# A change to a kernel

A Trainium2 kernel in raw Bass. Each change is traced through the code before it is run; then its result is given, and at the end why.

## The inputs

From the reference program:

~~~python
D_MODEL = 1024
BATCH = 1
SEQ = 512
DEPTH = 2
HEAD_DIM = 64
NSA_HEADS = 8
NSA_KV_GROUPS = 2
NSA_HPG = NSA_HEADS // NSA_KV_GROUPS
CMP_LEN = 32
CMP_STRIDE = 16
CMP_HIDDEN = 256
SEL_BLOCK = 64
SEL_TOPK = 16
WINDOW = 512
NSA_QBLOCK = 64
FORCE_BONUS = 1e4
GLA_HEADS = 4
GLA_DK = 32
GLA_DV = 64
GLA_RANK = 16
GLA_TAU = 16.0
GLA_CHUNK = 64
SG_GROUPS = 4
SG_CH = 64
SG_CHUNK = 128
NSA_W = NSA_HEADS * HEAD_DIM
GLA_W = GLA_HEADS * GLA_DV
SG_W = SG_GROUPS * SG_CH
D_MIX = NSA_W + GLA_W + SG_W
KV_W = NSA_KV_GROUPS * HEAD_DIM
IN_SIZES = (NSA_W, KV_W, KV_W, KV_W, KV_W, KV_W, KV_W, NSA_HEADS * 3,
            GLA_HEADS * GLA_DK, GLA_HEADS * GLA_DK, GLA_W, GLA_RANK, GLA_W, 2 * SG_W)
D_IN = sum(IN_SIZES)
D_FF = -(-8 * D_MODEL // (3 * 256)) * 256
ROPE_THETA = 10000.0
NORM_EPS = 1e-6
DEPTH_2 = 1
GRID_W = 64
CTX_LEN = 256
Q_BLOCK = 128
DIFF_HEADS = 4
DIFF_V_DIM = 2 * HEAD_DIM
DIFF_WIDTH = DIFF_HEADS * DIFF_V_DIM
GQA_Q_HEADS = 8
GQA_KV_HEADS = 2
def setup_inputs(seed=0):
    out = dict(first_inputs(seed))
    for name, value in second_inputs(seed + 1).items():
        if name != "x":
            out[name + "_2"] = value
    return out
def setup_inputs(seed=0):
    import zlib
    import numpy as np
    out = dict(_drawn_inputs(seed))
    spreads = {}
    factors = {'attn_norm': 4.719,
     'cmp_pos_k': 8.0,
     'cmp_pos_v': 3.573,
     'gla_b_up': 5.949,
     'gla_norm': 8.0,
     'sg_ln_g': 8.0,
     'sg_ln_b': 8.0,
     'ffn_norm': 4.953,
     'final_norm': 2.759,
     'b_mod_2': 6.382,
     'norm1_g_2': 8.0,
     'norm2_g_2': 8.0,
     'diff_lq1_2': 8.0,
     'diff_lk1_2': 8.0,
     'diff_lq2_2': 5.757,
     'diff_lk2_2': 3.771,
     'diff_subln_g_2': 8.0,
     'gqa_q_norm_g_2': 8.0,
     'gqa_k_norm_g_2': 8.0,
     'peer_wq_2': 3.835,
     'peer_subkeys_2': 3.808,
     'peer_u_2': 4.279,
     'peer_v_2': 3.805,
     'final_norm_g_2': 2.838}
    for name, (base, spread) in spreads.items():
        noise = np.random.default_rng([zlib.crc32(name.encode()), seed]).standard_normal(out[name].shape)
        drawn = base * np.exp(spread * noise) if base else spread * noise
        out[name] = __import__('jax').numpy.asarray(drawn.astype(out[name].dtype))
    for name, factor in factors.items():
        out[name] = (out[name] * factor).astype(out[name].dtype)
    return out
~~~

## The kernel

This version passes the check below. Parts that the changes do not touch are left out, as marked.

~~~python
import itertools
from contextlib import ExitStack
import numpy as np
import concourse.bass as bass
from concourse import mybir
F32 = mybir.dt.float32
F32R = mybir.dt.float32r
BF16 = mybir.dt.bfloat16
U32 = mybir.dt.uint32
ALU = mybir.AluOpType
ACT = mybir.ActivationFunctionType
AX_X = mybir.AxisListType.X
# ... lines 13 to 15 left out
S = 512
# ... lines 17 to 22 left out
NC_BLK = (S - 32) // 16 + 1
# ... lines 24 to 39 left out
def sbuf(nc, shape, dt):
    return nc.sbuf_tensor(f"sbuf{next(NAMES)}", shape, dt)
def psum(nc, shape, dt):
    return nc.psum_tensor(f"psum{next(NAMES)}", shape, dt)
class Sems:
    def __init__(self, nc, ctx):
        self.nc, self.ctx = nc, ctx
    def one(self, name, credit=0):
        handle = self.ctx.enter_context(self.nc.semaphore(f"{name}_{next(NAMES)}"))
# ... lines 49 to 152 left out
def turn_and_project(nc, C, weight, src, x, gate=None, up=None):
    with ExitStack() as ctx:
# ... lines 155 to 161 left out
        turned, highs, lows, high_done, low_done, mm_done, added = [sem.one(x) for x in (
            "turned", "highs_made", "lows_made", "high_done", "low_done", "mm_done", "added")]
# ... lines 164 to 173 left out
        def _(pe):
# ... lines 175 to 180 left out
            for m in range(KT):
                s = m % 2
                pe.wait_ge(low_done, m + 1)
                if m >= 2:
                    pe.wait_ge(added, m - 1)
# ... lines 186 to 189 left out
        def _(act):
# ... lines 191 to 200 left out
            for m in range(1, KT):
                heighten(m)
                if up is not None and m >= 3:
                    act.wait_ge(added, m - 2)
                    up.norm.scalar(act, x, m - 3)
            if up is not None:
                up.first_high(act)
                for m in range(KT - 3, KT - 1):
                    act.wait_ge(added, m + 1)
                    up.norm.scalar(act, x, m)
        @block.vector
        def _(dve):
# ... lines 213 to 222 left out
            for m in range(KT):
# ... lines 224 to 227 left out
                nc.vector.scalar_tensor_tensor(x[:, m, :], acc[:, m % 2, :], by, x[:, m, :], ALU.mult, ALU.add
                                               ).then_inc(added, 1)
# ... lines 230 to 235 left out
def down_and_modulation(nc, C, A, l, w, w_landed, w_high, w_low, x_high, x_low, x, ring, mod):
# ... lines 237 to 240 left out
    with ExitStack() as ctx:
# ... lines 242 to 245 left out
        high_done, low_done, mm_done, added = [sem.one(x) for x in ("high_done", "low_done", "mm_done", "added")]
# ... lines 247 to 268 left out
        def _(pe):
# ... lines 270 to 277 left out
            for m in range(KT):
                s = m % 2
                if m >= 2:
                    pe.wait_ge(added, m - 1)
# ... lines 282 to 297 left out
        def _(dve):
# ... lines 299 to 319 left out
            for m in range(KT):
# ... lines 321 to 325 left out
                nc.vector.tensor_tensor(x[:, m, :], acc[:, m % 2, :], x[:, m, :], ALU.add).then_inc(added, 1)
# ... lines 327 to 329 left out
class LateNorm:
    def __init__(self, nc, ctx, C, gain_src, squares, high, low):
        self.nc, self.C, self.gain_src, self.squares, self.high, self.low = nc, C, gain_src, squares, high, low
        sem = Sems(nc, ctx)
        self.gain, self.inv = [ctx.enter_context(sbuf(nc, x, F32)) for x in ([P, KT], [P, S])]
        self.gain_landed, self.highs, self.lows, self.squared, self.summed, self.total_made, self.rooted, self.inverted = [
            sem.one(x) for x in ("gain_landed", "highs_made", "lows_made", "squared", "summed", "total_made", "rooted", "inverted")]
# ... lines 337 to 371 left out
class FeedForward:
    def __init__(self, nc, ctx, weight, norm, w_high, w_low):
        assert FT % 2 == 0
        self.nc, self.weight, self.norm, self.w_high, self.w_low = nc, weight, norm, w_high, w_low
        sem = Sems(nc, ctx)
        self.w = ctx.enter_context(sbuf(nc, [P, 2, KT * P], F32))
        self.w_landed, self.high_done = sem.two("w_landed"), sem.two("high_done")
        self.low_done, self.mm_done = sem.two("low_done", 1), sem.two("mm_done", 1)
# ... lines 380 to 397 left out
    def run(self, x, prod, a_high, a_low, load_next):
# ... lines 399 to 401 left out
        with ExitStack() as ctx:
# ... lines 403 to 445 left out
                    split_next(0)
                    act.wait_ge(scaled[s], p + 1)
                    nc.scalar.activation(sig[:, s, :], sig[:, s, :], ACT.Silu).then_inc(gated[s], 1)
                    split_next(1)
                norm.scalar(act, x, KT - 1)
                norm.take_root(act, prod[:, 1, :], total[:, :])
                ahead(act, self.high, gate)
            @block.vector
            def _(dve):
                def multiply(p, s, split_next):
                    split_next(0)
                    dve.wait_ge(mm_done[0], 2 * p + s + 2)
                    dve.wait_ge(product[s], p + 1)
                    nc.vector.tensor_tensor(sig[:, s, :], acc[:, 2 * s, :], inv[:, :], ALU.mult).then_inc(scaled[s], 1)
                    split_next(1)
                    dve.wait_ge(kept[s], p + 1)
                    dve.wait_ge(gated[s], p + 1)
                    nc.vector.tensor_tensor(prod[:, s, :], sig[:, s, :], inv[:, :], ALU.mult).then_inc(scaled_gate[s], 1)
                    dve.wait_ge(scaled_gate[s], p + 1)
                    dve.wait_ge(mm_done[1], 2 * p + s + 2)
                    nc.vector.tensor_tensor(prod[:, s, :], prod[:, s, :], acc[:, 2 * s + 1, :],
                                            ALU.mult).then_inc(product[s], 1)
                    dve.wait_ge(product[s], p + 2)
                    nc.vector.tensor_copy(a_high[:, 2 * p + s, :], prod[:, s, :]).then_inc(rounded, 1)
                    dve.wait_ge(rounded, 2 * p + s + 1)
                    nc.vector.tensor_tensor(a_low[:, 2 * p + s, :], prod[:, s, :], a_high[:, 2 * p + s, :].bitcast(F32),
                                            ALU.subtract).then_inc(kept[s], 1)
                norm.vector(dve, x, KT - 1)
                norm.invert(dve, prod[:, 1, :])
# ... lines 475 to 482 stand in the diff
        self.kw = [min(P, keys - j * P) for j in range(self.kt)]
        self.q0 = [j * P if kind == "causal" else 0 for j in range(self.kt)]
        if kind == "small":
            self.pieces = [("small", None)]
        elif kind == "causal":
            self.pieces = [("row", t) for t in range(ST)]
        else:
            self.pieces = [("row", 0), ("row", 1), ("tails", 0), ("row", 2), ("row", 3), ("tails", 2)]
    def blocks(self, t):
        return t + 1 if self.kind == "causal" else self.kt
def running(counts):
    return [0] + list(itertools.accumulate(counts))
class Rows:
    def __init__(self, tiles, high, low, n):
        self.tiles, self.high, self.low, self.n = tiles, high, low, n
        self.results, self.used = len(tiles), len(tiles) * KT * P
    def loads(self, w):
        return [(w[:, m * KT * P:(m + 1) * KT * P], tile[0]) for m, tile in enumerate(self.tiles)]
    def finish(self, m):
        return self.tiles[m][1]
class Cols:
    def __init__(self, weight, width, dst, high, low, n):
        self.weight, self.width, self.dst, self.high, self.low, self.n = weight, width, dst, high, low, n
        self.each = min(S // width, n // P)
        self.results, self.used = n // P // self.each, KT * width
    def loads(self, w):
        return [(w[:, 0:self.used].rearrange("p (k c) -> p k c", k=KT), self.weight.rearrange("(k p) c -> p k c", p=P))]
    def finish(self, m):
        return "plain"
class Projection:
    Z = 4
    def __init__(self, nc, ctx, C, units, tables=(None, None, None), tables_landed=None, tables_need=0):
        self.nc, self.C, self.units = nc, C, units
        self.cos, self.sin, self.rot = tables
        self.tables_landed, self.tables_need = tables_landed, tables_need
        self.w = ctx.enter_context(sbuf(nc, [P, 2, max(x.used for x in units)], F32))
        self.w_landed = Sems(nc, ctx).two("w_landed")
        self.need, loaded = [], [0, 0]
        for u, unit in enumerate(units):
            loaded[u % 2] += len(unit.loads(self.w[:, u % 2, :]))
            self.need.append(16 * loaded[u % 2])
# ... lines 524 to 526 left out
    def run(self, front=None, late=None, x=None, x_landed=None, load_ahead=None):
# ... lines 528 to 531 left out
        res0 = running([unit.results for unit in units])
        how = [units[u].finish(m) for u, m in results]
        norms, ropes = running(["norm" in x for x in how]), running(["rope" in x for x in how])
# ... lines 535 to 771 left out
                    for k in range(KT):
                        late.add(dve, k)
                for r in range(R + 2):
                    if r < R and first(r) and results[r][0] + 1 < U and (r or late is None):
                        lower(results[r][0] + 1)
                    if late is not None and r == 1:
                        late.invert(dve, root_row[:, :])
                        dve.wait_ge(late.inverted, 1)
                    if late is not None and 1 <= r <= by_rows:
                        scale(r - 1)
                    if front is not None:
                        front.vector(dve, r, total, late)
                    if 1 <= r < R + 1 and "norm" in how[r - 1]:
                        normalise(r - 1)
                    if r >= 2 and "rope" in how[r - 2]:
                        rotate(r - 2)
def warm_up(nc, C, bank):
    for _ in range(WARM):
        nc.tensor.matmul(bank[:, :], C.ident_r[:, :], C.ident_r[:, :].unsqueeze(1).to_broadcast([P, S // P, P]),
                         start=True, stop=True)
def attention(nc, C, items, q_src, k_src, v_src, n_q, n_k, n_v, keypad, dv, out, gates=None, own_mask=None, lam=None,
              subln=None, side=None):
    N = len(items)
    wide = dv == P
    HALVES = 2 if wide else 1
    NT = ST // HALVES
    W = dv + 1
    KTM = max(x.kt for x in items)
    RING, LEAD = 3 if side else 4, 2
    piece0 = running([len(x.pieces) for x in items])
    block0 = running([x.kt for x in items])
    qs_by = running([x.first_q for x in items])
# ... lines 804 to 811 stand in the diff
        q_in, k_in = sb([P, RING, S]), sb([P, RING, keypad])
        q_twice, q_low = sb([P, n_q, S], F32R), sb([HD + 1, n_q, S], F32R)
        k_both, k_one = sb([P, n_k, keypad], F32R), sb([HD + 1, n_k, keypad], F32R)
        v = sb([P, n_v, KTM, W])
        prob = sb([P, 2, KTM, S])
        rowmax, top = sb([P, 4, 2, ST]), sb([P, 4, ST])
        minus = sb([P, 4, ST], F32R)
        floor, rden, factor = sb([P, 2, ST]), sb([P, 2, ST]), sb([P, 2, ST])
        part = sb([P, 2, NT, dv])
        if wide:
            gain, squares = sb([P, P]), sb([P, ST, P])
            ssq, root, rms = sb([P, N // 2, ST]), sb([P, N // 2, ST]), sb([P, N // 2, ST])
        scores = ctx.enter_context(psum(nc, [P, 2, S], F32))
        shifted = ctx.enter_context(psum(nc, [P, 2, S], F32))
        summed = ctx.enter_context(psum(nc, [P, 3 if wide else SUMS + 1, S], F32))
        if not wide:
            sums_sb = sb([W, SUMS, S])
        row = ctx.enter_context(psum(nc, [P, S], F32))
        q_landed, k_landed = [[sem.one(f"{n}_landed{r}") for r in range(RING)] for n in "qk"]
        v_landed = [sem.one(f"v_landed{r}") for r in range(n_v)]
        (q_high, q_lowered, k_high, k_lowered, scores_made, max_read, minus_made, row_made, row_placed, shifted_made,
         exp_read, pv_done, pv_half, ones_set, floored, inverted, factored, taken, added, top_made, gain_landed,
         squared, rooted, scaled, sums_copied, sums_turned) = [
            sem.one(x) for x in (
                "q_high", "q_lowered", "k_high", "k_lowered", "scores_made", "max_read", "minus_made", "row_made",
                "row_placed", "shifted_made", "exp_read", "pv_done", "pv_half", "ones_set", "floored", "inverted",
                "factored", "taken", "added", "top_made", "gain_landed", "squared", "rooted", "scaled", "sums_copied", "sums_turned")]
        block = ctx.enter_context(nc.Block())
        def result(i, u):
            tiles = slice(u * NT, (u + 1) * NT)
            at = (i // 2 if wide else items[i].q) * dv
            return out[:, tiles, at:at + dv]
        @block.sync
        def _(sp):
            for i in range(N):
                x = items[i]
                if x.first_k:
# ... lines 849 to 851 left out
                    for half in range(2):
                        sp.dma_start(k_in[half * HD:(half + 1) * HD, r, 0:x.pad], k_src(x.k)).then_inc(k_landed[r], 16)
                if x.first_q:
# ... lines 855 to 857 left out
                    for half in range(2):
                        sp.dma_start(q_in[half * HD:(half + 1) * HD, r, :], q_src(x.q)).then_inc(q_landed[r], 16)
                if x.first_v:
                    at = v[0:x.keys, x.v, 0, 0:dv] if x.keys < P else v[:, x.v, 0:x.kt, 0:dv]
# ... lines 862 to 864 left out
                if i == 0 and wide:
                    sp.dma_start(gain[:, :], subln.to_broadcast([P, P])).then_inc(gain_landed, 16)
        @block.tensor
        def _(pe):
            def raw(i, n):
                x = items[i]
                kind, t = x.pieces[n]
                at = piece0[i] + n
                bank = at % 2
                if n == 0:
                    pe.wait_ge(q_high, qs_by[i] + x.first_q)
                    pe.wait_ge(k_lowered, ks_by[i] + x.first_k)
# ... lines 877 to 879 left out
                if kind == "small":
                    for t in range(ST):
                        nc.tensor.matmul(scores[:, bank, t * 32:t * 32 + x.pad], qt(t), k_both[:, x.k, 0:x.pad],
                                         start=True, stop=True)
                        mm = nc.tensor.matmul(scores[:, bank, t * 32:t * 32 + x.keys], C.ident_b[:, :],
                                              own_mask[0][:, t, 0:x.keys], start=False, stop=True, skip_group_check=True)
                elif kind == "row":
                    n = (t + 1) * P if x.kind == "causal" else min(S, x.keys)
                    mm = nc.tensor.matmul(scores[:, bank, 0:n], qt(t), k_both[:, x.k, 0:n], start=True, stop=True)
                    if x.kind == "causal":
                        mm = nc.tensor.matmul(scores[:, bank, n - P:n], C.ident_b[:, :], C.mask_q[:, :],
                                              start=False, stop=True, skip_group_check=True)
                else:
                    for u in range(2):
                        w = x.keys - S
                        mm = nc.tensor.matmul(scores[:, bank, u * w:(u + 1) * w], qt(t + u), k_both[:, x.k, S:x.keys],
# ... lines 896 to 905 left out
            def shift(i, j):
                x = items[i]
                at = block0[i] + j
                if j == 0:
                    pe.wait_ge(row_placed, i + 1)
                    pe.wait_ge(q_lowered, qs_by[i] + x.first_q)
                    pe.wait_ge(k_lowered, ks_by[i] + x.first_k)
# ... lines 913 to 918 left out
                if x.kind == "causal":
                    mm = nc.tensor.matmul(shifted[:, at % 2, x.q0[j]:x.q0[j] + P], C.ident_b[:, :], C.mask_k[:, :],
                                          start=False, stop=True, skip_group_check=True)
                if x.kind == "small":
                    mm = nc.tensor.matmul(to, C.ident_b[0:x.keys, 0:x.keys], own_mask[1][0:x.keys, :],
                                          start=False, stop=True, skip_group_check=True)
                mm.then_inc(shifted_made, 1)
            def values(i, t):
                x = items[i]
                u, tt = t // NT, t % NT
                half = HALVES * i + u
                if t == 0 and x.first_v:
                    pe.wait_ge(v_landed[x.v], 16)
                if tt == 0 and half >= 3:
                    pe.wait_ge(taken, half - 2)
                pe.wait_ge(exp_read, block0[i] + x.blocks(t))
                for j in range(x.blocks(t)):
                    mm = nc.tensor.matmul(summed[:, half % 3, tt * W:(tt + 1) * W], prob[0:x.kw[j], i % 2, j, t * P:(t + 1) * P],
# ... lines 937 to 942 left out
            def sums(i, j):
                x = items[i]
                if j == 0:
                    if x.first_v:
# ... lines 947 to 963 left out
            for i in range(LEAD):
                for n in range(len(items[i].pieces)):
# ... lines 966 to 968 left out
            for i in range(N):
                x = items[i]
                ahead = [] if i + LEAD >= N else list(range(len(items[i + LEAD].pieces)))
                late = [] if i == 0 else list(range(ST if wide else items[i - 1].kt))
                for j in range(x.kt):
                    shift(i, j)
                    if j == min(1, x.kt - 1) and i + 1 < N:
# ... lines 976 to 980 left out
                    for t in late[:-(-len(late) // left)]:
                        if wide:
# ... lines 983 to 986 left out
                    if j == x.kt - 1 and not wide and i >= 2:
# ... lines 988 to 990 left out
            for t in range(ST if wide else items[-1].kt):
                if wide:
                    values(N - 1, t)
                else:
                    sums(N - 1, t)
            if not wide:
                turn_sums(N - 2)
                turn_sums(N - 1)
        @block.vector
        def _(dve):
# ... lines 1001 to 1004 left out
            def maxima(i, steps=()):
                steps = list(steps)
                x = items[i]
                if i >= 4:
                    dve.wait_ge(minus_made, i - 3)
                for n, (kind, t) in enumerate(x.pieces):
# ... lines 1011 to 1013 left out
                    if kind == "small":
                        op = nc.vector.tensor_reduce(rowmax[:, i % 4, 0, :],
                                                     scores[:, bank, 0:ST * 32].rearrange("p (t n) -> p t n", n=32)
                                                     [:, :, 0:x.keys], AX_X, ALU.max)
                    elif kind == "row":
                        n = (t + 1) * P if x.kind == "causal" else min(S, x.keys)
# ... lines 1020 to 1025 left out
                        left = len(x.pieces) - (at - piece0[i])
                        for step in steps[:len(steps) // left]:
                            side.vector(dve, step)
                        steps = steps[len(steps) // left:]
                dve.wait_ge(max_read, piece0[i + 1])
                if i >= 4:
                    dve.wait_ge(row_made, i - 3)
                if x.kind == "full":
                    nc.vector.tensor_tensor(top[:, i % 4, :], rowmax[:, i % 4, 0, :], rowmax[:, i % 4, 1, :],
                                            ALU.max).then_inc(top_made, 1)
                    dve.wait_ge(top_made, i + 1)
                    most = top[:, i % 4, :]
                else:
                    most = rowmax[:, i % 4, 0, :]
                nc.vector.tensor_scalar(minus[:, i % 4, :], most, MAX_FLOOR, -1.0, ALU.max,
                                        ALU.mult).then_inc(minus_made, 1)
            def finish(i, u):
                x = items[i]
                half = HALVES * i + u
                w = half % 2
                if not wide:
                    dve.wait_ge(sums_turned, i + 1)
                elif u == HALVES - 1:
                    dve.wait_ge(pv_done, i + 1)
                else:
                    dve.wait_ge(pv_half, i + 1)
                got = summed[:, half % 3 if wide else SUMS, 0:NT * W].rearrange("p (t d) -> p t d", d=W)
                if half >= 2:
                    dve.wait_ge(taken, half - 1)
                sums = got[:, :, dv]
                if x.kind == "small":
                    nc.vector.tensor_scalar(floor[:, w, 0:NT], sums, 1e-30, None, ALU.max).then_inc(floored, 1)
                    dve.wait_ge(floored, half + 1)
                    sums = floor[:, w, 0:NT]
                nc.vector.reciprocal(rden[:, w, 0:NT], sums).then_inc(inverted, 1)
# ... lines 1061 to 1067 stand in the diff
                elif wide and i % 2:
                    nc.vector.tensor_scalar(factor[:, w, 0:NT], rden[:, w, 0:NT], lam[:, 0:1], None,
                                            ALU.mult).then_inc(factored, 1)
                    dve.wait_ge(factored, HALVES * (i // 2) + u + 1)
                    by = factor
                to = result(i, u)
                if adds_to(i):
                    n = adds_by[i] + u
                    if n >= 2:
                        dve.wait_ge(added, n - 1)
                    to = part[:, n % 2, :, :]
                nc.vector.tensor_tensor(to, got[:, :, 0:dv], by[:, w, 0:NT].unsqueeze(2).to_broadcast([P, NT, dv]),
                                        ALU.mult).then_inc(taken, 1)
            def square(h):
                d = out[:, :, h * P:(h + 1) * P]
                dve.wait_ge(added, 2 * h + 2)
                nc.vector.tensor_tensor(squares[:, :, :], d, d, ALU.mult).then_inc(squared, 1)
                dve.wait_ge(squared, 2 * h + 1)
                nc.vector.tensor_reduce(ssq[:, h, :], squares[:, :, :], AX_X, ALU.add).then_inc(squared, 1)
            for i in range(LEAD):
                maxima(i)
            for i in range(N):
                steps = range(block0[i], block0[i + 1])
                if i + LEAD < N:
                    maxima(i + LEAD, steps)
                elif side:
                    for step in steps:
                        side.vector(dve, step)
                if wide and i:
                    for u in range(HALVES):
                        finish(i - 1, u)
                if not wide and i >= 2:
                    finish(i - 2, 0)
                if wide and i >= 3 and i % 2:
                    square((i - 3) // 2)
            if not wide:
                finish(N - 2, 0)
            for u in range(HALVES):
                finish(N - 1, u)
            if wide:
                square(N // 2 - 1)
# ... lines 1109 to 1112 left out
                for h in range(N // 2):
# ... lines 1114 to 1122 left out
        def _(act):
            def heighten(i):
                x = items[i]
                if x.first_k:
# ... lines 1127 to 1130 left out
                if x.first_q:
# ... lines 1132 to 1134 left out
            def placed(i):
                act.wait_ge(row_made, i + 1)
                nc.scalar.activation(q_low[HD:HD + 1, items[i].q, :], row[0:1, :], ACT.Copy).then_inc(row_placed, 1)
# ... lines 1138 to 1142 left out
            for i in range(min(LEAD + 1, N)):
                heighten(i)
            placed(0)
            for i in range(N):
                x = items[i]
                if side and i >= 2:
                    copy_sums(i - 2)
                for j in range(x.kt):
# ... lines 1151 to 1156 left out
                    if j == min(1, x.kt - 1) and i + 1 < N:
                        placed(i + 1)
                    if j == 0:
                        if not wide and not side and i >= 2:
                            copy_sums(i - 2)
                        if i + LEAD + 1 < N:
                            heighten(i + LEAD + 1)
                    if side:
                        side.scalar(act, block0[i] + j)
            if not wide:
                copy_sums(N - 2)
                copy_sums(N - 1)
            if wide:
                act.wait_ge(squared, N)
                nc.scalar.activation(root[:, :, :], ssq[:, :, :], ACT.Sqrt, bias=C.eps[:, 0:1],
                                     scale=1 / P).then_inc(rooted, 1)
        @block.gpsimd
        def _(pool):
            def lower(i):
                x = items[i]
                if x.first_k:
                    n, r = ks_by[i], ks_by[i] % RING
                    pool.wait_ge(k_high, n + 1)
                    nc.gpsimd.tensor_tensor(k_both[0:HD, x.k, 0:x.pad], k_in[0:HD, r, 0:x.pad],
                                            k_one[0:HD, x.k, 0:x.pad].bitcast(F32), ALU.subtract).then_inc(k_lowered, 1)
                if x.first_q:
                    n, r = qs_by[i], qs_by[i] % RING
                    pool.wait_ge(q_high, n + 1)
                    nc.gpsimd.tensor_tensor(q_low[0:HD, x.q, :], q_in[0:HD, r, :], q_twice[0:HD, x.q, :].bitcast(F32),
                                            ALU.subtract).then_inc(q_lowered, 1)
# ... lines 1187 to 1193 stand in the diff
            for i in range(min(LEAD + 1, N)):
                lower(i)
            for i in range(N):
                if i + LEAD + 1 < N:
                    lower(i + LEAD + 1)
                if side:
                    for step in range(block0[i], block0[i + 1]):
                        side.pool(pool, step)
                    if i >= LEAD and adds_to(i - LEAD):
                        add(i - LEAD, 0)
                elif adds_to(i):
                    for u in range(HALVES):
                        add(i, u)
            if side:
                for i in range(N - LEAD, N):
                    add(i, 0)
def load_and_cast(nc, moves, src_q, src_k, cmp_q, cmp_k):
    with ExitStack() as ctx:
        sem = Sems(nc, ctx)
        q, k = ctx.enter_context(sbuf(nc, [P, ST, 32], F32)), ctx.enter_context(sbuf(nc, [32, S], F32))
        landed, cast = sem.one("landed"), sem.one("cast")
        block = ctx.enter_context(nc.Block())
        @block.sync
        def _(sp):
            sp.dma_start(q[:, :, :], src_q).then_inc(landed, 16)
            sp.dma_start(k[:, :], src_k).then_inc(landed, 16)
            for (dst, src), moved in moves:
                sp.dma_start(dst, src).then_inc(moved, 16)
# ... lines 1222 to 1226 left out
class FrontWork:
    def __init__(self, nc, ctx, C, A, l, zT, w1_first, gates, rank_d, kc_d, vc_d, h_high, h_low):
        self.nc, self.C, self.A, self.l, self.zT, self.gates, self.rank_d = nc, C, A, l, zT, gates, rank_d
        self.kc_d, self.vc_d, self.h_high, self.h_low = kc_d, vc_d, h_high, h_low
        nb = NC_BLK
        sem = Sems(nc, ctx)
        sb = lambda shape, dt=F32: ctx.enter_context(sbuf(nc, shape, dt))
        self.w, self.w_high, self.w_low = sb([P, KT, 40]), sb([P, KT, 40], F32R), sb([P, KT, 40], F32R)
        self.g, self.r = sb([40, S]), sb([40, S])
        self.w1s = (w1_first, sb([P, 16, 256]))
        self.raw, self.w2s, self.poss = sb([P, 4, S]), sb([P, 2, 2, HD]), sb([P, 2, 16])
        self.blocks, self.hidt, self.hid = sb([P, 2, 16, 2 * nb]), sb([2 * nb, 2, 256]), sb([P, 4, 2 * nb])
        self.kc_cos, self.kc_sin = sb([HD, 2 * nb]), sb([HD, 2 * nb])
        self.kc, self.kcos, self.ksin = sb([HD, 2 * nb]), sb([HD, 2 * nb]), sb([HD, 2 * nb])
        self.kout, self.vc = sb([HD, 2 * nb + 1]), sb([nb, 2, HD])
        (self.small_landed, self.w1_landed, self.raw_landed, self.small_high, self.small_low, self.gates_mm, self.made,
         self.gates_turned, self.gates_taken, self.hid_mm, self.blocks_made, self.hidt_made, self.hid_turned, self.hid_made,
         self.kc_mm, self.kc_copied, self.turned, self.vc_mm, self.parts_made, self.roped, self.vc_made, self.stored) = [
            sem.one(x) for x in (
                "small_landed", "w1_landed", "raw_landed", "small_high", "small_low", "gates_mm", "made", "gates_turned",
                "gates_taken", "hid_mm", "blocks_made", "hidt_made", "hid_turned", "hid_made", "kc_mm", "kc_copied", "turned",
                "vc_mm", "parts_made", "roped", "vc_made", "stored")]
# ... lines 1249 to 1268 left out
    def last_sync(self, sp):
        nb = NC_BLK
# ... lines 1271 to 1277 left out
    def tensor(self, pe, r, banks, rot, tokens_taken):
        nc, C, nb = self.nc, self.C, NC_BLK
# ... lines 1280 to 1325 left out
    def scalar(self, act, r, banks):
        nc, nb = self.nc, NC_BLK
# ... lines 1328 to 1333 left out
        if r == 7:
            act.wait_ge(self.gates_turned, 1)
            nc.scalar.activation(self.gates[:, :, :], banks[:, 1, 0:96].rearrange("p (t c) -> p t c", t=ST),
# ... lines 1337 to 1352 left out
    def vector(self, dve, r, banks, late):
        nc, nb = self.nc, NC_BLK
# ... lines 1355 to 1380 left out
class SideBranches:
    H, DK, LEVELS = 4, 32, [1] + GLA_LEVELS
    def __init__(self, nc, ctx, C, A, l, zT, ztok, rank_d, scratch, out):
        self.nc, self.C, self.A, self.l = nc, C, A, l
        self.zT, self.ztok, self.rank_d, self.out = zT, ztok, rank_d, out
        sem = Sems(nc, ctx)
        sb = lambda shape: ctx.enter_context(sbuf(nc, shape, F32))
        self.q, self.k, self.b, self.diff, self.decay = [sb([P, S]) for _ in range(5)]
        self.qd, self.kd = sb([P, 2, self.H, S // 2]), sb([P, 2, S])
        self.rank, self.wup, self.bup, self.norm = sb([16, S]), sb([16, P]), sb([P, 1]), sb([P, HD])
        self.v, self.r = sb([P, ST, 256]), sb([P, ST, 256])
        self.near, self.mask = sb([P, ST * self.H, P]), sb([P, 8, P])
        self.osq = self.qd[:, 0, :, :].rearrange("p h s -> p (h s)")
        self.ssq, self.root, self.inv = sb([P, 16]), sb([P, 16]), sb([P, 16])
        self.mean, self.var, self.sroot, self.sinv = sb([P, ST]), sb([P, ST]), sb([P, ST]), sb([P, ST])
        self.causal, self.sbias = sb([P, P]), sb([P, 4])
        self.far = scratch[:, 0:6, :]
        self.vu = scratch[:, 0:4, :]
        self.sq = scratch[:, 4:6, :].rearrange("p a (b c) -> p (a b) c", c=256)
        self.w = scratch[:, 6, :].rearrange("p (g i) -> p g i", g=4)
        self.lng, self.lnb = scratch[:, 7, 0:256], scratch[:, 7, 256:512]
        self.bank = ctx.enter_context(psum(nc, [P, S], F32))
        self.mask_landed = sem.one("mask_landed")
        (self.zeroed, self.up_landed, self.sg_landed, self.gla_landed, self.filled, self.bank_read, self.gate_made, self.soft_made,
         self.scanned, self.diffed, self.decayed, self.factors,
         self.silu_made, self.gained, self.o_copied, self.o_squared, self.o_summed, self.o_rooted, self.o_scaled,
         self.sg_gelu, self.sg_mean, self.sg_centred, self.sg_square, self.sg_var, self.sg_rooted, self.sg_inv,
         self.sg_normed, self.sg_weights, self.side_out) = [sem.one(x) for x in (
             "zeroed", "up_landed", "sg_landed", "gla_landed", "side_filled", "side_bank_read", "gate_made", "soft_made", "scanned",
             "diffed", "decayed", "factors_made", "silu_made", "gained", "o_copied",
             "o_squared", "o_summed", "o_rooted", "o_scaled", "sg_gelu", "sg_mean", "sg_centred", "sg_square", "sg_var",
             "sg_rooted", "sg_inv", "sg_normed", "sg_weights", "side_out")]
        self.base = [3] + [8 + 6 * n for n in range(8)] + [55]
        fills = [(0, "up", 0, 0)] + [(self.base[0] + t, "level", 0, t) for t in range(ST)]
        for n in range(1, 9):
            fills += [(self.base[n] + 2 * t, "level", n, t) for t in range(2)]
        fills += [(self.base[9] + t, "level", 9, t) for t in range(4)]
        fills += [(12, "gate", 0, 0), (18, "gate", 1, 0)]
        fills += [(60 + t, "out", 0, t) for t in range(ST)]
        self.fill_at = {step: (f, what, n, t) for f, (step, what, n, t) in enumerate(sorted(fills))}
        assert len(self.fill_at) == len(fills)
        self.last_fill = {n: max(f for f, what, m, _ in self.fill_at.values() if what == "level" and m == n)
                          for n in range(len(self.LEVELS))}
        self.pairs = {8: [(0, 0, 1), (1, 2, 3)], 9: [(2, 0, 2), (3, 0, 3), (4, 1, 2), (5, 1, 3)]}
        self.pair_at = {(j, i): at for pairs in self.pairs.values() for at, j, i in pairs}
    LOADS = (2, 5, 6, 7)
    def load(self, sp, i):
# ... lines 1428 to 1433 left out
        if i == 5:
            for dst, src in ((self.vu, tokens(T_V, 512)), (self.w, A["sg_w"][l]), (self.sbias[:, :], A["sg_b"][l]),
                             (self.lng, A["sg_lng"][l].to_broadcast([P, 256])),
                             (self.lnb, A["sg_lnb"][l].to_broadcast([P, 256])), (self.causal[:, :], A["c_causal"])):
# ... lines 1438 to 1445 left out
        if step not in self.fill_at:
# ... lines 1447 to 1511 left out
        if step in self.fill_at and self.fill_at[step][1] == "out":
# ... lines 1513 to 1521 left out
        if step in self.fill_at:
# ... lines 1523 to 1616 left out
    def differences(self, dve, n):
        nc, s = self.nc, self.LEVELS[n]
        half = s // 2
# ... lines 1620 to 1626 left out
        ref = bv[:, :, half - 1:half].to_broadcast([P, S // s, half])
        nc.vector.tensor_tensor(dv[:, :, half:s], bv[:, :, half:s], ref, ALU.subtract).then_inc(self.diffed, 1)
        nc.vector.tensor_tensor(dv[:, :, 0:half], ref, bv[:, :, 0:half], ALU.subtract).then_inc(self.diffed, 1)
    def pool(self, pool, step):
# ... lines 1631 to 1636 left out
        if step == 3:
            pool.wait_ge(self.sg_landed, 96)
            nc.gpsimd.tensor_tensor(self.w, self.w, self.causal[:, :].unsqueeze(1).to_broadcast([P, 4, P]),
# ... lines 1640 to 1719 left out
class QueryPicks:
    T, Z, NEAR, KEPT = TOPK, 4, 4, 112
    def __init__(self, nc, ctx, C, A, high, low):
        self.nc, self.C, self.A, self.high, self.low = nc, C, A, high, low
        self.w = ctx.enter_context(sbuf(nc, [P, 2, 2 * KT * P], F32))
        self.w_landed = Sems(nc, ctx).two("w_landed")
# ... lines 1726 to 1729 left out
    def run(self, stream, ids, weights, iota, iota_landed):
        nc, C, A, w, T, Z, KEPT = self.nc, self.C, self.A, self.w, self.T, self.Z, self.KEPT
        with ExitStack() as ctx:
# ... lines 1733 to 1753 left out
            def _(sp):
                for h in range(PH):
                    if h >= 2:
                        sp.wait_ge(scored, h - 1)
                    for p in range(2):
                        sp.dma_start(kk[:, h % 2, p, :], A["keys"][2 * h + p]).then_inc(keys_landed[h % 2], 16)
# ... lines 1760 to 1934 left out
def peer_experts(nc, C, xT, hT, h_tok, stream, ids, weights, ut, u, v, u_in, y, x_d):
# ... lines 1936 to 1954 left out
    with ExitStack() as ctx:
# ... lines 1956 to 2040 left out
        def _(pe):
# ... lines 2042 to 2045 left out
            def gates(n):
# ... lines 2047 to 2067 left out
            def down(s):
                pe.wait_ge(w_made, s + 1)
                pe.wait_ge(v_landed[s % HELD], 16 * (s // HELD + 1))
                for t in range(ST - GT):
                    for half in range(2):
                        mm = nc.tensor.matmul(y_ps[:, 2 * t + half, :], w[:, s % 3, t * P:(t + 1) * P],
                                              v_in[:, s % HELD, half * S:(half + 1) * S], start=(s == 0), stop=(s == NKEY - 1))
                mm.then_inc(y_made, 1)
            for n in range(GROUPS):
                gates(n)
            for s in range(NKEY):
                up(s)
                if s + GROUPS < QUARTERS * GROUPS:
                    gates(s + GROUPS)
# ... lines 2082 to 2237 left out
INPUTS = dict(
# ... lines 2239 to 2246 left out
    gq_g=(P, 1), gk_g=(P, 1), wq=(2 * PH, P, D), keys=(2 * PH, P, NKEY),
    peer_ut=(NKEY, P, D), peer_u=(NKEY * NKEY, D), peer_v=(NKEY * NKEY, D),
    c_ident=(P, P), c_ones64=(P, P), c_rot=(P, P), c_rot2=(P, P), c_cos=(P, S), c_sin=(P, S), c_cos2=(P, S),
    c_sin2=(P, S), c_kcos=(HD, 2 * NC_BLK), c_ksin=(HD, 2 * NC_BLK), c_causal=(P, P), c_levels=(P, 8, P),
# ... lines 2251 to 2297 left out
def block1(nc, A, C, xT, hT, mod, keep):
# ... lines 2299 to 2302 left out
    kc_d, vc_d = dram("kc", (2, HD, NC_BLK + 1)), dram("vc", (2, NC_BLK, HD))
    gates = keep.enter_context(sbuf(nc, [P, ST, 24], F32))
# ... lines 2305 to 2307 left out
    load_and_cast(nc, [((xT[:, k, :], A["xT"][k * P:(k + 1) * P, :]), x_landed[k]) for k in range(KT)],
                  A["c_cmp_q"], A["c_cmp_k"], cmp_q, cmp_k)
    with nc.Fori(0, DEPTH) as l:
        with ExitStack() as ctx:
            heads = ctx.enter_context(sbuf(nc, [P, ST, D], F32))
            w1_first = heads[:, :, :].rearrange("p t (a c) -> p (t a) c", c=256)
            with ExitStack() as c2:
                sb = lambda shape, dt=F32: c2.enter_context(sbuf(nc, shape, dt))
                cos, sin, rot = sb([P, S]), sb([P, S]), sb([P, P])
                h_high, h_low = sb([P, KT, S], F32R), sb([P, KT, S], F32R)
                tables_landed = Sems(nc, c2).one("tables_landed")
                late = LateNorm(nc, c2, C, A["gains1"][l], hT, h_high, h_low)
                ends = [("rope", roped[at:at + P, :]) for at in (0, 128, 256, 384)]
                ends += [("plain", zT[Z_KC:Z_KC + P, :]), ("plain", zT[Z_VC:Z_VC + P, :])]
                ends += [("rope", roped[at:at + P, :]) for at in (512, 640)]
                ends += [("plain", zT[Z_GQ:Z_GQ + P, :]), ("plain", zT[Z_GK:Z_GK + P, :])]
                made = [(A["w_fm"][l][i], how, None, dst) for i, (how, dst) in enumerate(ends)]
                units = [Rows(made[i:j], h_high, h_low, S) for i, j in ((4, 5), (5, 6), (0, 2), (2, 4), (6, 8), (8, 10))]
                units += [Cols(A["w_tm"][l][:, c:c + 256], 256, ztok[:, c:c + 256], h_high, h_low, S)
                          for c in range(0, T_COLS, 256)]
                projection = Projection(nc, c2, C, units, (cos, sin, rot), tables_landed, 48)
                front = FrontWork(nc, c2, C, A, l, zT, w1_first, gates, rank_d, kc_d, vc_d, h_high, h_low)
                def load_ahead(sp):
                    late.load(sp)
                    projection.load(sp, 0)
                    projection.load(sp, 1)
                    for dst, src in ((cos, "c_cos"), (sin, "c_sin"), (rot, "c_rot")):
                        sp.dma_start(dst[:, :], A[src]).then_inc(tables_landed, 16)
                    front.load(sp)
# ... lines 2337 to 2344 stand in the diff
                return roped[krow[b] + g * HD:krow[b] + (g + 1) * HD, :] if b else kc_d[g]
            def v_src(v):
                b, g = v // 2, v % 2
                cols = slice(vcol[b] + g * HD, vcol[b] + (g + 1) * HD) if b else None
                return ztok[:, cols].rearrange("(t p) d -> p t d", p=P) if b else vc_d[g]
            attention(nc, C, items, lambda h: roped[h * HD:(h + 1) * HD, :], k_src, v_src, 8, 6, 6, S, HD, heads,
                      gates=gates, own_mask=(cmp_q, cmp_k), side=side)
            c2.close()
            down_landed = Sems(nc, ctx).one("w_down_landed")
            split = ctx.enter_context(sbuf(nc, [P, 2 * KT * S + 4 * KT * P], F32R))
            part = lambda at, *dims: split[:, at:at + dims[0] * dims[1]].rearrange("p (a b) -> p a b", a=dims[0])
            norm = LateNorm(nc, ctx, C, A["gains2"][l], hT, part(0, KT, S), part(KT * S, KT, S))
            up = FeedForward(nc, ctx, A["w_ffn"][l], norm, part(2 * KT * S, 2, KT * P),
                             part(2 * KT * S + 2 * KT * P, 2, KT * P))
            turn_and_project(nc, C, A["w_out"][l], heads, xT, up=up)
            a_high, a_low = [ctx.enter_context(sbuf(nc, [P, FT, S], F32R)) for _ in range(2)]
            free = heads[:, :, :].rearrange("p t d -> p (t d)")
            w_down, prod = free[:, 0:FT * P], free[:, FT * P:FT * P + 2 * S].rearrange("p (a s) -> p a s", a=2)
            up.run(xT, prod, a_high, a_low,
                   lambda sp: sp.dma_start(w_down, A["w_down"][l][0]).then_inc(down_landed, 16))
            down_and_modulation(nc, C, A, l, w_down, down_landed, part(0, 2, FT * P), part(2 * FT * P, 2, FT * P),
                                lambda k: a_high[:, k, :], lambda k: a_low[:, k, :], xT,
                                hT[:, :, :].rearrange("p (a k) s -> p a (k s)", a=2), mod)
        nc.all_engine_barrier()
    with ExitStack() as ctx:
        gain = ctx.enter_context(sbuf(nc, [P, KT], F32))
        rmsnorm(nc, C, xT, gain[:, :], xT, gain_src=A["gain_end"])
def block2(nc, A, C, xT, hT, mod):
    dram = lambda name, shape: nc.dram_tensor(name, shape, F32).ap()
# ... lines 2374 to 2376 left out
    with ExitStack() as ctx:
# ... lines 2378 to 2414 left out
        with ExitStack() as c2:
            mixed = c2.enter_context(sbuf(nc, [P, ST, D], F32))
            attention(nc, C, [Item(m, m, m // 2, "full", N2, True, True, m % 2 == 0) for m in range(8)],
                      lambda m: qr[m * HD:(m + 1) * HD, :], lambda m: kr[m * HD:(m + 1) * HD, :],
                      lambda v: tokens(v * P, P), 8, 8, 4, N2, P, mixed, lam=lam, subln=A["subln"])
            attention(nc, C, [Item(h, h // 4, h // 4, "full", N2, True, h % 4 == 0, h % 4 == 0) for h in range(8)],
# ... lines 2421 to 2454 left out
def constants():
# ... lines 2456 to 2460 left out
    def turned(half):
        r = np.zeros((P, P), f)
        for m in range(P):
            if m % (2 * half) < half:
                r[m + half, m] = -1
            else:
                r[m - half, m] = 1
        return r
    c["c_rot"], c["c_rot2"] = turned(32), turned(16)
    def table(pos, half):
        inv = (1.0 / (f(10000.0) ** (np.arange(half, dtype=f) / f(half)))).astype(f)
# ... lines 2472 to 2476 left out
    cos, sin = table(np.arange(NC_BLK) * 16 + 31, 32)
# ... lines 2478 to 2497 left out
def tiles(w):
    K, N = w.shape
    return np.ascontiguousarray(w.reshape(K // P, P, N // P, P).transpose(2, 1, 0, 3).reshape(N // P, P, K))
def columns(v):
    return np.ascontiguousarray(v.reshape(-1, P).T)
def laid_out(I):
# ... lines 2504 to 2514 left out
    small = cat((1280, 24), (1816, 16))
    a["w_small"] = small.reshape(DEPTH, KT, P, 40).transpose(0, 2, 1, 3)
# ... lines 2517 to 2541 left out
    a["keys"] = I["peer_subkeys_2"][0].reshape(2 * PH, NKEY, P).transpose(0, 2, 1)
# ... lines 2543 to 2546 left out
def kernel(**inputs):
# ... lines 2548 to 2550 left out
    arrays = laid_out({n: np.asarray(v) for n, v in inputs.items()})
    args = {}
    for n, shape in INPUTS.items():
        assert arrays[n].shape == tuple(shape), (n, arrays[n].shape, shape)
        args[n] = nc.dram_tensor(n, shape, F32, kind="ExternalInput").ap()
    out = nc.dram_tensor("out_x", (D, S), F32, kind="ExternalOutput").ap()
# ... lines 2557 to 2559 left out
~~~

## The check

Each version is built for the chip and then run in the instruction-level simulator with its race detector on. The run must end, and the outputs must be finite and agree with the reference within bounds. A version can fail by a data race, a semaphore race, a deadlock, NaN or inf, wrong values, a read of memory that it has not written, or a refusal by the build. The simulator fills memory that was never written with NaN and refuses most reads of bytes that still belong to an earlier tile. The race detector takes semaphore waits and drains, with what follows from them, as order. Queue order serves between TensorE's matmuls and transposes, except in the row-tile case below; on another engine it does not order a compute instruction's write after an earlier compute instruction's read, whatever the distance. It also counts as data races, when nothing orders them, two engines on one PSUM bank and 32-partition quadrant, reads included; two matmuls from different row tiles of one tiling mode into one bank and quadrant; and two Pool instructions in which different Q7 cores both read or both write the same 16 partitions, the cores being counted from each operand's start partition. A wait on an engine's compute instruction covers its earlier compute instructions. Most reads of SBUF or PSUM bytes last written under another tensor's name are refused, padding included.

## Change 1, to the kernel above

~~~diff
--- before.py
+++ after.py
@@ -475,8 +475,8 @@
                 dve.wait_ge(norm.inverted, 1)
                 ahead(dve, self.lower, multiply)
 class Item:
-    def __init__(self, q, k, v, kind, keys, first_q=False, first_k=False, first_v=False):
-        self.q, self.k, self.v, self.kind, self.keys = q, k, v, kind, keys
+    def __init__(self, q, k, v, kind, keys, first_q=False, first_k=False, first_v=False, branch=0):
+        self.q, self.k, self.v, self.kind, self.keys, self.branch = q, k, v, kind, keys, branch
         self.first_q, self.first_k, self.first_v = first_q, first_k, first_v
         self.kt = (keys + P - 1) // P
         self.pad = keys + keys % 2
@@ -804,8 +804,9 @@
     ks_by = running([x.first_k for x in items])
     SUMS = 1 if side else 2
     def adds_to(i):
-        return (gates is not None and i >= n_q) or (wide and i % 2 == 1)
+        return (gates is not None and not items[i].first_q) or (wide and i % 2 == 1)
     adds_by = running([HALVES * adds_to(i) for i in range(N)])
+    earlier_add = [next((j for j in reversed(range(i)) if adds_to(j) and items[j].q == items[i].q), None) for i in range(N)]
     with ExitStack() as ctx:
         sem = Sems(nc, ctx)
         sb = lambda shape, dt=F32: ctx.enter_context(sbuf(nc, shape, dt))
@@ -1061,7 +1062,7 @@
                 dve.wait_ge(inverted, half + 1)
                 by = rden
                 if gates is not None:
-                    nc.vector.tensor_tensor(factor[:, w, :], rden[:, w, :], gates[:, :, 3 * x.q + i // n_q],
+                    nc.vector.tensor_tensor(factor[:, w, :], rden[:, w, :], gates[:, :, 3 * x.q + x.branch],
                                             ALU.mult).then_inc(factored, 1)
                     dve.wait_ge(factored, i + 1)
                     by = factor
@@ -1187,7 +1188,9 @@
             def add(i, u):
                 n = adds_by[i] + u
                 pool.wait_ge(taken, HALVES * i + u + 1)
-                if n >= n_q:
+                if not wide and earlier_add[i] is not None:
+                    pool.wait_ge(added, adds_by[earlier_add[i]] + 1)
+                if wide and n >= n_q:
                     pool.wait_ge(added, n - n_q + 1)
                 place = result(i, u)
                 nc.gpsimd.tensor_tensor(place, part[:, n % 2, :, :], place, ALU.add).then_inc(added, 1)
@@ -2337,8 +2340,10 @@
                 projection.run(front, late, xT, x_landed, load_ahead)
             c2 = ctx.enter_context(ExitStack())
             side = SideBranches(nc, c2, C, A, l, zT, ztok, rank_d, hT, heads)
-            items = [Item(h, 2 * b + h // 4, 2 * b + h // 4, kind, keys, b == 0, h % 4 == 0, h % 4 == 0)
-                     for b, kind, keys in ((0, "small", NC_BLK), (1, "causal", S), (2, "causal", S)) for h in range(8)]
+            items = [Item(step - lag, 2 * b + (step - lag) // 4, 2 * b + (step - lag) // 4, kind, keys, b == 1,
+                          (step - lag) % 4 == 0, (step - lag) % 4 == 0, b)
+                     for step in range(10) for b, lag, kind, keys in ((1, 0, "causal", S), (0, 1, "small", NC_BLK),
+                                                                      (2, 2, "causal", S)) if 0 <= step - lag < 8]
             krow, vcol = (None, 512, 640), (None, T_VS, T_VW)
             def k_src(k):
                 b, g = k // 2, k % 2
~~~

### Trace

1. Diff by hunk.
- `Item` gains `branch`, default 0.
- `adds_to` becomes `not items[i].first_q`. `earlier_add` lists, per item, the last earlier adding item with the same `q`.
- The gate column becomes `3 * x.q + x.branch`. This touches `factor`, `gates` and `factored`.
- Pool `add` waits `added >= adds_by[earlier_add[i]] + 1` when not wide. The old `n >= n_q` wait is kept for wide only.
- `items` in block1 is now interleaved: branch 1 with lag 0, branch 0 ("small") with lag 1, branch 2 with lag 2. `first_q` sits on branch 1.

2. The new item order, run by hand. Write c for branch 1, s for small, w for branch 2. Step 0 gives c0 (i=0). Step 1 gives c1 (1), s0 (2). Step 2 gives c2 (3), s1 (4), w0 (5). Step 3 gives c3 (6), s2 (7), w1 (8). Step 7 gives c7 (18), s6 (19), w5 (20). Step 8 gives s7 (21), w6 (22), and step 9 gives w7 (23). N = 24, with 8*1 + 16*4 = 72 blocks as before, so the side steps still total 72.

3. Are q, k and v loaded before use? Each q is first on its c item, which precedes s and w of the same head. `first_k` falls at i = 0, 2, 5, 9, 13, 17 with k = 2, 0, 4, 3, 1, 5. All six indices are distinct and each is marked on its first head. The v indices match, and `v_landed[x.v]` is one semaphore per index, needing 16. Load order is sound.

4. Can sync starve the side work? Pool's `step == 3` waits `sg_landed` 96, whose loads come from `if i == 5`. RING is 3. Up to item 5 the q loads are number 0, 1, 2 and the k loads 0, 1, 2, so no ring slot has to be reused before that load. Item 6 reuses q slot 0, and `lower(0)` runs in Pool's opening loop. The guards at lines 849 to 857 and any waits at 1428 to 1433 are left out. The printed counts show no new obstacle.

5. Is row `q_low[HD:HD + 1, items[i].q, :]` overwritten while still read? `placed(i+1)` runs in iteration i. The closest items with equal q are 0 and 2 (q=0) and 21 and 23 (q=7), distance 2. `placed(2)` comes in iteration 1, where ScalarE consumes item 1's shifted blocks. Those matmuls follow item 0's shifts on TensorE, whose matmuls complete in program order (the Trainium skill's TensorE page). The exact wait is in lines 1151 to 1156, left out. Nothing printed opens a hole.

6. Pool adds. Adding items are i = 2, 4, 5, 7, 8, ... with n = 0, 1, 2, 3, 4. For w0 (i=5), `earlier_add` is 2, so the wait is `added >= 1`, which is add n=0: the right one. For w7 (i=23), the earlier one is i=21, again its own ordinal plus 1. An s item has no earlier add. Its place was written by the c item's VectorE multiply, and `taken >= i + 1` covers that earlier increment too. The last `add(22, 0)` and `add(23, 0)` are both w items. `part[:, n % 2]` is guarded by `added >= n - 1`, and Pool issues add n-2 at least two iterations earlier. The adds hold.

7. Gate columns. c uses 3q+1, s uses 3q+0, w uses 3q+2, the same pairing as the old `i // n_q`. `factored` is raised once for every item, and `dve.wait_ge(factored, i + 1)` still counts correctly. `inverted` is also raised per item, against `half + 1`.

8. Other counts in `finish` tied to the item index. Does any semaphore increase only for some kinds? These lines are not in the diff:
`if x.kind == "small":`
`nc.vector.tensor_scalar(floor[:, w, 0:NT], ...).then_inc(floored, 1)`
`dve.wait_ge(floored, half + 1)`
With dv = 64, `wide` is false, so HALVES = 1 and half = i. In the old order the small items were i = 0..7. The k-th small item had half = k, and `floored` reached k + 1, exactly the wait.

9. The new order, same lines. VectorE iteration 2 runs `finish(0, 0)` on c0, which skips the branch, so `floored` = 0. Iteration 3 runs `finish(1, 0)` on c1, again 0. Iteration 4 runs `finish(2, 0)` on s0: the increment makes `floored` = 1, then the wait demands half + 1 = 3. The next increments belong to s1 (i=4) and s2 (i=7), both later on this same VectorE queue, behind the blocked wait.

10. Could another instruction raise `floored`? It is created inside `attention`, and the only printed increment is this one. The old first wait was for 1 directly after the first increment, up to 8 for the eighth, so one increment per small item satisfies the passing version exactly. An unseen increment would have to supply two before item 2. The left-out parts of `finish`'s surroundings give no reason for that, and `finish` is printed across these lines.

11. What stops around it: VectorE never issues the reciprocal for item 2, so `taken` stays at 2. Pool's `add(2, 0)` waits `taken >= 3`. VectorE also stops issuing `maxima(7)` and its side steps, so TensorE's later work stalls, and ScalarE follows. No engine can release VectorE.

12. The wide attention and the second grouped attention. `Item` there has `first_q` True and `branch` 0, `gates` is None, and no small item exists. In wide, n reaches at most 7 against n_q = 8, as before. They are unchanged.

13. Weighing. The interleaving, adds and gate columns are consistent, and no printed line shows a race before VectorE iteration 4. The wait for `floored` 3 with value 1 is certain on every schedule, in the first layer. Forecast: a deadlock at the first small item's floor wait.

Verdict before the run: it deadlocks (chance of passing: 2 in 100).

### Result

The version deadlocked.

~~~text
DeadlockException: Deadlock detected!
simulate(): machine quiescent with 13 timeline(s) still parked — deadlock:
  Core 0: DVE waits for an instruction of its own.
  The program has branches, so an instruction said to be still to come may never run.
  Core 0: DVE is stuck at I-3079 (Reciprocal, kernel.py:1061): floored_226 (Sem222) is 1 and must be >= 3. DVE I-3077 (TensorScalarPtr, kernel.py:1058) adds 1 on each pass of its loop, and DVE is stuck in that loop at I-3079; 7 more instructions would add to it.
  Core 0: SP is stuck at I-1637 (DMACopy, kernel.py:860): q_lowered_213 (Sem209) is 4 and must be >= 5. PL I-3931 (TensorTensor, kernel.py:1186) adds 1 on each pass of its loop, and PL is st
~~~

## Trying a fix

Steps 8 and 9 found this: DVE stops at the `Reciprocal` of line 1061 with `floored_226` at 1 and 3 required, item 2 being the first small item. The wait must count small items, not all items; a running count supplies that and keeps the interleaving.

~~~diff
--- before.py
+++ after.py
@@ -807,4 +807,5 @@
         return (gates is not None and not items[i].first_q) or (wide and i % 2 == 1)
     adds_by = running([HALVES * adds_to(i) for i in range(N)])
+    floors_by = running([HALVES * (x.kind == "small") for x in items])
     earlier_add = [next((j for j in reversed(range(i)) if adds_to(j) and items[j].q == items[i].q), None) for i in range(N)]
     with ExitStack() as ctx:
@@ -1057,5 +1058,5 @@
                 if x.kind == "small":
                     nc.vector.tensor_scalar(floor[:, w, 0:NT], sums, 1e-30, None, ALU.max).then_inc(floored, 1)
-                    dve.wait_ge(floored, half + 1)
+                    dve.wait_ge(floored, floors_by[i] + u + 1)
                     sums = floor[:, w, 0:NT]
                 nc.vector.reciprocal(rden[:, w, 0:NT], sums).then_inc(inverted, 1)
~~~

The small items now wait for 1 to 8, each reached by the increment just before. `floor` slot reuse stays covered by the wait on `taken`, since a finished multiply follows its reciprocal. No memory or semaphore is added. The remaining risk is a second fault past item 2 in the left-out side steps, sums turning or ring guards, which this deadlock may have hidden; the printed counts for adds, gates and row placement all hold, so passing is likely. Chance of passing: 85 in 100.

The patched version passed the check.

The pass confirms the recount of `floored` and uncovers no second fault; the patched version was not run on a chip. The patch cures the fault: each small item still waits for its own floor write, with no order added and nothing of the change given up. The reuse of the row in step 5 rests on a wait in left-out lines, which the printed counts do not show. No printed line shows another place to mend.

## Why change 1 failed

A wait can pass only if enough increments can run before it. The rule comes from the code and the message. What protected these lines before the change was the item order: the small items came first, so the item index was also their ordinal. A chip would hang too, since the Trainium skill's hang page lists unsatisfiable semaphore waits as a cause.

The trace in hindsight. Steps 8 and 9 decided it. The item indices in step 2, the add ordinals in step 6 and `taken` at 2 in step 11 recount correctly. Steps 4 and 5 rested partly on left-out guards, and step 10 allowed for an unseen increment; the message settles the latter, naming one adder. The pass of the patched version, which changes only this wait, also settles for the check the doubts about load order, row reuse, adds and gate columns.

To carry over. When a change reorders work items, recount every wait whose threshold uses the item index while its semaphore is raised only for some of the items, including in lines the diff does not touch.
